# A change to a kernel

A Trainium2 kernel in Tile for eight cores. Each change is traced through the code before it is run; then its result is given, and at the end why.

## The inputs

From the reference program:

~~~python
D_MODEL = 2048
BATCH = 1
SEQ = 256
DEPTH = 2
GRID_W = 64
CTX_LEN = 256
HEAD_DIM = 128
BLOCK = 128
ROPE_THETA = 10000.0
EPS = 1e-6
NEG_INF = -1e30
A_HEADS = 8
A_KV_HEADS = 2
A_GROUP = A_HEADS // A_KV_HEADS
WINDOW = 128
A_WIDTH = A_HEADS * HEAD_DIM
A_KV = A_KV_HEADS * HEAD_DIM
B_WIDTH = 1024
HYENA_ORDER = 2
HYENA_BANDS = 16
HYENA_EMB = 1 + 2 * HYENA_BANDS
HYENA_HID = 64
SHORT_CONV = 3
DECAY_TARGET = 1e-2
DECAY_MAX = abs(math.log(DECAY_TARGET)) / 0.3
DECAY_MIN = abs(math.log(DECAY_TARGET)) / 1.5
C_HEADS = 8
C_KV_HEADS = 2
C_GROUP = C_HEADS // C_KV_HEADS
C_WIDTH = C_HEADS * HEAD_DIM
C_KV = C_KV_HEADS * HEAD_DIM
M_HEADS = 8
Q_LORA = 512
KV_LORA = 256
NOPE_DIM = 128
ROPE_DIM = 64
V_DIM = 128
QK_DIM = NOPE_DIM + ROPE_DIM
M_WIDTH = M_HEADS * V_DIM
BRANCH = A_WIDTH + B_WIDTH
EVEN_SPLIT = (A_WIDTH, A_KV, A_KV, 3 * B_WIDTH, BRANCH)
ODD_SPLIT = (C_WIDTH, C_KV, C_KV, Q_LORA, KV_LORA, ROPE_DIM, BRANCH)
EVEN_IN = sum(EVEN_SPLIT)
~~~

The reference program's inputs, by name, type and shape, before any split over the cores:

~~~text
x: bfloat16 [1, 256, 2048]
c: bfloat16 [1, 2048]
ctx: bfloat16 [1, 256, 2048]
c_ctx: bfloat16 [2048]
ada_w: bfloat16 [2, 2048, 6144]
ada_b: bfloat16 [2, 6144]
norm_g: bfloat16 [2, 2048]
w_out: bfloat16 [2, 2048, 2048]
ev_w_in: bfloat16 [1, 2048, 6656]
ev_qn_g: bfloat16 [1, 128]
ev_kn_g: bfloat16 [1, 128]
ev_sink: bfloat16 [1, 8]
ev_conv_w: bfloat16 [1, 3, 3072]
ev_conv_b: bfloat16 [1, 3072]
hy_w1: bfloat16 [1, 33, 64]
hy_b1: bfloat16 [1, 64]
hy_f1: bfloat16 [1, 64]
hy_w2: bfloat16 [1, 64, 64]
hy_b2: bfloat16 [1, 64]
hy_f2: bfloat16 [1, 64]
hy_w3: bfloat16 [1, 64, 4096]
hy_bias: bfloat16 [1, 2, 1024]
od_w_in: bfloat16 [1, 2048, 4416]
od_qn_g: bfloat16 [1, 128]
od_kn_g: bfloat16 [1, 128]
od_cq_g: bfloat16 [1, 512]
od_ckv_g: bfloat16 [1, 256]
od_wuq: bfloat16 [1, 512, 1536]
od_wukv: bfloat16 [1, 256, 2048]
od_mq_g: bfloat16 [1, 192]
od_mk_g: bfloat16 [1, 192]
~~~

## The kernel

This version passes the check below. Parts that the changes do not touch are left out, as marked.

~~~python
import math
import numpy as np
import ml_dtypes
import concourse.bass as bass
from concourse import mybir
from concourse.libnrt import PhysicalAddress
from concourse.replica_groups import get_dma_mask_from_physical, logical_to_physical_core_id
BF = mybir.dt.bfloat16
F32 = mybir.dt.float32
FR = mybir.dt.float32r
ALU = mybir.AluOpType
ACT = mybir.ActivationFunctionType
AX = mybir.AxisListType
CB = ("core_a", "core_b", "hbm")
G8 = [list(range(8))]
EPS = 1e-6
L = 256
def input_shard_spec():
    return {
        "w_out": (None, None, CB),
        "od_wuq": (None, None, CB),
        "od_wukv": (None, None, CB),
        "ev_sink": (None, CB),
    }
def _tables():
    t = {}
    def rope(n_rot):
        pos = np.arange(L)
        row, col = (pos // 64).astype(np.float32), (pos % 64).astype(np.float32)
        nf = n_rot // 4
        inv = (10000.0 ** (-np.arange(nf, dtype=np.float32) / nf)).astype(np.float32)
        ang = np.concatenate([row[:, None] * inv, col[:, None] * inv], -1).astype(np.float32)
        c, s = np.cos(ang).T, np.sin(ang).T
        return np.stack([np.concatenate([c, c], 0), np.concatenate([s, s], 0)], 1).astype(np.float32)
# ... lines 35 to 40 left out
    def perm(n):
        h = n // 2
        p = np.zeros((n, n), np.float32)
        for d in range(h):
            p[d, d + h] = -1.0
            p[d + h, d] = 1.0
        return p.T.copy()
# ... lines 48 to 76 left out
def kernel(tc, ins, outs):
    nc = tc.nc
    V, S, P, T, DQ = nc.vector, nc.scalar, nc.gpsimd, nc.tensor, nc.sync
# ... lines 80 to 84 left out
    with es:
# ... lines 86 to 88 left out
        def next_phase(name):
            if phase[0] is not None:
                phase[0].__exit__(None, None, None)
            phase[0] = tc.sbuf_pool(name=name, bufs=1, reuse_waits="tile") if name else None
            if name:
                phase[1] = phase[0].__enter__()
# ... lines 95 to 98 left out
        def acc(shape=(128, 512), dt=F32):
            return accp.tile(list(shape), dt, name="acc", tag="acc")
        def misc(shape=(128, 512), dt=F32):
            return mp.tile(list(shape), dt, name="misc", tag="misc")
        def mm(out, lhsT, rhs, start, stop):
            T.matmul(out, lhsT, rhs, start=start, stop=stop)
        def warm(n):
            pw = misc()
            for i in range(n):
                mm(pw[:], wo0[0][:, 0, 0:128], wo0[0][:, 0:2, :].rearrange("p a n -> p (a n)"), True, True)
        def tmp(shape, dt, tag, bufs=None):
            return phase[1].tile(list(shape), dt, name=tag, tag=tag, bufs=bufs)
        I32 = mybir.dt.int32
        def weave(*gs):
            gs = list(gs)
            while gs:
                for g in list(gs):
                    if next(g, gs) is gs:
                        gs.remove(g)
        def rsqrt_g(dst, src, scale, n, p=128, its=2):
            if scale is None:
                x = src
            else:
                x = tmp((128, n), F32, f"rsx{n}", 2)[0:p]
                yield V.tensor_scalar(x, src, scale, EPS, op0=ALU.mult, op1=ALU.add)
# ... lines 124 to 132 left out
        def rsqrt(*a, **k):
            weave(rsqrt_g(*a, **k))
        def gathers(items):
            with tc.collective(replica_groups=G8, shared_outs=[d for d, _ in items], sems=len(items)) as cc:
                for i, (d, s) in enumerate(items):
                    cc.remote_dma_broadcast_einops(d, s, remote_sem=cc.sems[i], repeat="R p f -> S p R f")
                for i, (d, s) in enumerate(items):
                    cc.wait_inc(cc.sems[i], 16, acquire=[d])
        EN = mybir.EngineType
# ... lines 142 to 145 left out
        def after(dst, src):
            DQ.dma_start(out=dst[0:1, 0, 0:2], in_=src[0:1, 0, 0:2])
        hv = cp.tile([4, 64], BF, name="hv")
# ... lines 149 to 159 left out
        ident = cp.tile([128, 128], F32, name="ident")
        DQ.dma_start(out=ident[:], in_=tabs["ident"][:, :])
        adaw = {}
        def load_ada(l, part, hold=False):
            w = wp.tile([128, 16, 256], BF, name=f"ada{l}{part}", tag="ada", bufs=2)
            if hold:
                V.tensor_copy(w[0:1, 0, 0:4], ss[0:1, :])
            DQ.dma_start(out=w[:], in_=ins["ada_w"][l].rearrange("(k p) n -> p k n", p=128)[:, :, ds(pid * 256 + part * 2048, 256)])
            adaw[l, part] = w
        vb = cp.tile([32, 128], BF, name="vb")
        V.memset(vb[:], 0.0)
        ones_m = cp.tile([128, 128], F32, name="ones_m")
        V.memset(ones_m[:], 1.0)
        ones128 = cp.tile([128, 128], FR, name="ones128")
        V.tensor_scalar(ones128[:], ones_m[:], 1.0 / 128, None, op0=ALU.mult)
        ones1 = cp.tile([128, 128], FR, name="ones1")
        V.tensor_copy(ones1[:], ones_m[:])
        onesb = cp.tile([128, 128], BF, name="onesb")
        V.memset(onesb[:], 1.0)
        ss = cp.tile([128, 4], F32, name="ss")
# ... lines 180 to 182 left out
        identb = cp.tile([128, 128], BF, name="identb")
        crow = cp.tile([32, 128], BF, name="crow")
        P.dma_start(out=crow[0:16, :], in_=ins["c"][0].rearrange("(k p) -> k p", p=128))
        P.dma_start(out=crow[16:32, :], in_=ins["c_ctx"][:].rearrange("(k p) -> k p", p=128))
        va = cp.tile([8, 256], BF, name="va")
        P.dma_start(out=va[0:6, :], in_=ins["ada_b"].rearrange("l (t n) -> (l t) n", t=3)[:, ds(pid * 256, 256)])
        P.dma_start(out=va[6:8, :], in_=ins["norm_g"][:, ds(pid * 256, 256)])
        load_ada(0, 1)
        rows = {}
        def vrow(name, src, n, w=128):
            r = sum(x[1] for x in rows.values())
            rows[name] = (r, n)
            DQ.dma_start(out=vb[r:r + n, 0:w], in_=src)
        wev = ins["ev_w_in"][0].rearrange("(k p) n -> p k n", p=128)
        W0 = {}
        def w4(name, shape=(128, 16, 128)):
            return wp.tile(list(shape), BF, name=name, tag="w4", bufs=6)
        def load_w0(name, off, hold=None):
            w = w4("w0" + name)
            if hold is not None:
                after(w, hold)
            DQ.dma_start(out=w[:], in_=wev[:, :, ds(off, 128)])
            W0[name] = w
        HYO = 1536
# ... lines 207 to 224 left out
        U0 = {(c, hl): wp.tile([128, 8, 512], BF, name=f"U0{c}{hl}", tag="u0" + "abcd"[2 * c + hl]) for c in range(2) for hl in range(2)}
        wod = ins["od_w_in"][0].rearrange("(k p) n -> p k n", p=128)
        w1a = [wp.tile([128, 4, 1024], BF, name=f"w1a{i}") for i in range(2)]
        def load_w1a(i):
            if i > 1:
                w1a.append(wp.tile([128, 4, 1024], BF, name=f"w1a{i}", tag=f"ob{i - 2}"))
            DQ.dma_start(out=w1a[i][:], in_=wod[:, 4 * i:4 * i + 4, 1024:2048])
        def w0tail():
# ... lines 233 to 239 left out
            DQ.dma_start(out=idft[:].bitcast(F32), in_=tabs["idft"][:, :, :])
            load_w0("gb", pid * 128 + 5632)
            load_w0("k", kvh * 128 + 1024)
            load_w0("v", kvh * 128 + 1280)
# ... lines 244 to 265 left out
        R = {"wo0": []}
        w1r = wp.tile([128, 16, 320], BF, name="w1r", tag="w1r")
        wuq = wp.tile([128, 4, 192], BF, name="wuq")
        wukv = wp.tile([128, 2, 256], BF, name="wukv")
        perm64 = cp.tile([64, 64], F32, name="perm64")
        r128o = cp.tile([128, 2, 32], F32, name="r128o")
        r64o = cp.tile([64, 2, 32], F32, name="r64o")
        r64 = cp.tile([64, 2, 256], F32, name="r64")
        dft = wp.tile([128, 2, 512], FR, name="dft", tag="dft")
        idft = wp.tile([128, 4, 256], FR, name="idft", tag="idft")
        r128x = cp.tile([128, 2, 128], F32, name="r128x")
        perm = cp.tile([128, 128], F32, name="perm")
        r128 = cp.tile([128, 2, 256], F32, name="r128")
        sink = cp.tile([128, 1], BF, name="sink")
        mask = cp.tile([128, 2, 256], BF, name="mask")
        def stat_gather(ssl, name):
            SG = cp.tile([128, 8, 4], F32, name="SG" + name)
            gathers([(SG[:], ssl)])
            tot = cp.tile([128, 4], F32, name="tot" + name)
            V.tensor_reduce(tot[:], SG[:].rearrange("p r i -> p i r"), axis=AX.X, op=ALU.add)
            r = cp.tile([128, 4], F32, name="rst" + name)
            rsqrt(r[:], tot[:], 1.0 / 2048, 4)
            return r
        def rows_bc(r, n=4, out=None):
            pb = out if out is not None else misc((128, 512))
            for i in range(n):
                dh = tmp((128, 128), BF, "rdh", 4)
                S.activation(dh[:], identb[:], ACT.Copy, scale=r[:, i:i + 1])
                dl = tmp((128, 128), BF, "rdl", 4)
                V.scalar_tensor_tensor(dl[:], identb[:], r[:, i:i + 1], dh[:], op0=ALU.mult, op1=ALU.subtract)
                mm(pb[:, i * 128:(i + 1) * 128], onesb[:], dh[:], True, False)
                mm(pb[:, i * 128:(i + 1) * 128], onesb[:], dl[:], False, True)
            return pb
# ... lines 299 to 303 left out
        scb = cp.tile([128, 2, 2, 16], BF, name="scb")
        V.tensor_copy(scb[:, 0].rearrange("p s k -> p (s k)"), cs[:])
        V.tensor_tensor(scb[:, 1].rearrange("p s k -> p (s k)"), cs[:], scb[:, 0].rearrange("p s k -> p (s k)"), op=ALU.subtract)
        xown = cp.tile([128, 2, 512], BF, name="xown")
# ... lines 308 to 323 left out
        def ada(l, part):
            ada_post(l, part, ada_mm(l, part))
        def ada_mm(l, part, pa=None):
            pa = misc((128, 2, 2, 2)) if pa is None else pa
            for c in range(2):
                for k in range(16):
                    mm(pa[:, c], adaw[l, part][:, k, c * 128:(c + 1) * 128], scb[:, :, :, k], k == 0, k == 15)
            return pa
        def ada_post(l, part, pa):
            s = tmp((128, 2, 2), F32, "adas", 2)
            r = cp.tile([128, 2, 2], F32, name=f"adar{l}{part}")
            V.tensor_copy(s[:], pa[:, :, 1, :])
            for c in range(2):
                V.scalar_tensor_tensor(r[:, c, :], pa[:, c, 0, :], vaT[:, c, 3 * l + part:3 * l + part + 1], s[:, c, :], op0=ALU.add, op1=ALU.add)
            if part == 1:
                for c in range(2):
                    V.tensor_scalar(r[:, c, :], r[:, c, :], 1.0, vaT[:, c, 6 + l:7 + l], op0=ALU.add, op1=ALU.mult)
            adar[l, part] = r
        TWO_PI = 2 * math.pi
# ... lines 343 to 345 left out
        MAGIC = 12582912.0
        def sin_layer(ps, bi, fi):
            a = tmp((64, 256), F32, "sina")
            V.tensor_scalar(a[:], ps, hvT[:, bi:bi + 1], hvT[:, fi:fi + 1], op0=ALU.add, op1=ALU.mult)
            n = tmp((64, 256), F32, "sinn")
            V.tensor_scalar(n[:], a[:], 1.0 / TWO_PI, MAGIC, op0=ALU.mult, op1=ALU.add)
            V.tensor_scalar(n[:], n[:], MAGIC, None, op0=ALU.subtract)
            for cc_ in (C1, C2, C3):
                V.scalar_tensor_tensor(a[:], n[:], -cc_, a[:], op0=ALU.mult, op1=ALU.add)
            V.tensor_scalar(a[:], a[:], 3.1415925, -3.1415925, op0=ALU.min, op1=ALU.max)
            h = tmp((64, 256), F32, "sinh", 2)
            S.activation(h[:], a[:], ACT.Sin)
            return h
        SG = cp.tile([128, 8, 4], F32, name="SG0")
        gathers([(SG[:], ss[:])])
        vaT = cp.tile([128, 2, 8], F32, name="vaT")
        hvT = cp.tile([64, 4], F32, name="hvT")
        hw1f = tmp((33, 64), F32, "hw1f")
        hw2f = tmp((64, 64), F32, "hw2f")
        def warm0(n):
            pw = misc()
            for _ in range(n):
                mm(pw[:], xo[:, 0, 0:128], xo[:, 0:2, :].rearrange("p a n -> p (a n)"), True, True)
        xa = tmp((128, 2, 512), F32, "xa")
        tot = cp.tile([128, 4], F32, name="tot0")
        rst = cp.tile([128, 4], F32, name="rst0")
        def fill_x():
            yield
            yield
            yield V.tensor_copy(hw1f[:], hw1[:])
            yield V.tensor_copy(hvT[:], phv)
            yield V.tensor_copy(hw2f[:], hw2[:])
            yield V.tensor_copy(vaT[:], pva)
            yield ada_post(0, 1, pa01)
# ... lines 380 to 393 left out
        for i in range(4):
            if i % 2 == 0:
                S.activation(dhl[:, 1, i, :], identb[:], ACT.Copy, scale=rl0[:, i:i + 1])
            else:
                V.tensor_scalar(dhl[:, 1, i, :], identb[:], rl0[:, i:i + 1], None, op0=ALU.mult)
        for h in range(2):
# ... lines 400 to 422 left out
        def utile():
            return [up.tile([128, 2, 2, 128], F32, name=f"u{i}", tag=f"u{i}") for i in range(2)]
        PIECES = [(c, hl) for c in range(2) for hl in range(2)]
        def piece(ps, nm, pi, last=3, first=0, r0=0, r1=8):
            c, hl = PIECES[pi]
            for R in range(r0, r1):
                mm(ps[:], W0[nm][:, 2 * R + c, :], U0[c, hl][:, R, :], pi == first and R == 0, pi == last and R == 7)
# ... lines 430 to 468 left out
        vbT = cp.tile([128, 32], F32, name="vbT")
        V.tensor_copy(vbT[:], pvb[:])
        def vec(name, i=0, n=128):
            c = rows[name][0] + i
            return vbT[0:n, c:c + 1]
        def conv3(ps, si, o=None):
            taps = [vec("cw", 3 * j + si) for j in range(3)]
            o = o if o is not None else tmp((128, 2, 256), F32, f"cv{si}")
            pv = ps[:].rearrange("p (s t) -> p s t", s=2)
            S.activation(o[:], pv, ACT.Identity, scale=taps[1], bias=vec("cb", si))
            V.scalar_tensor_tensor(o[:, :, 1:256], pv[:, :, 0:255], taps[0], o[:, :, 1:256], op0=ALU.mult, op1=ALU.add)
            V.scalar_tensor_tensor(o[:, :, 0:255], pv[:, :, 1:256], taps[2], o[:, :, 0:255], op0=ALU.mult, op1=ALU.add)
            return o
        z = conv3(pz, 2, wp.tile([128, 2, 256], F32, name="cvz", tag="oa"))
        piece(px2, "x2", 0)
        pk = utile()
        for ft in range(4):
            for c in range(2):
                mm(pk[ft // 2][:, ft % 2], dft[:, c, ft * 128:(ft + 1) * 128], sd[:, c, 0 if ft < 2 else 1], c == 0, c == 1)
        pny = misc((128, 2, 128))
        for c in range(2):
            mm(pny[:], dft[:, c, 256:384], sd[:, c, 0], c == 0, c == 1)
        KA = cp.tile([128, 2, 2, 128], F32, name="KA")
        KB = cp.tile([128, 2, 2, 128], F32, name="KB")
        KD = cp.tile([128, 2, 2, 128], F32, name="KD")
# ... lines 494 to 500 left out
        def lc_tr(zt):
            pzt = misc((128, 2, 2, 128))
            for c in range(2):
                for s in range(2):
                    T.transpose(pzt[:, c, s, :], zt[:, s, c * 128:(c + 1) * 128], ident[:])
            zT = tmp((128, 2, 256), FR, "zT")
            S.copy(zT[:], pzt[:].rearrange("p c s n -> p c (s n)"))
            return zT
        def lc_dft(zT, order):
# ... lines 510 to 513 left out
            Y = tmp((128, 4, 2, 128), FR, "Y")
# ... lines 515 to 526 left out
        def lc_inv(Y, zt, order, xm, zname):
            py = misc((128, 2, 256))
            for s in range(2):
                for fc in range(4):
                    mm(py[:, s], Y[:, fc, s, :], idft[:, fc, :], fc == 0, fc == 3)
            zn = tmp((128, 2, 256), F32, zname)
            V.scalar_tensor_tensor(zn[:], zt[:], vec("hb", order), py[:], op0=ALU.mult, op1=ALU.add)
            V.tensor_tensor(zn[:], zn[:], xm, op=ALU.mult)
            return zn
        def tokss(ps, n, d, r_name, its=2):
            sq = tmp((128, 512), FR, "sq")
            S.activation(sq[0:d, 0:n], ps, ACT.Square)
            pss = misc((128, 4, 2))
            for i in range(n // 128):
                mm(pss[:, i, :], sq[0:d, i * 128:(i + 1) * 128], ones1[0:d, 0:2], True, True)
            r = tmp((128, 4), F32, r_name)
            rsqrt(r[:, 0:n // 128], pss[:, 0:n // 128, 0], 1.0 / d, n // 128, its=its)
            return r
        def gained(ps, g, n, d=128):
            o = tmp((128, 512), F32, "hq", 2)
            S.activation(o[0:d, 0:n], ps, ACT.Copy, scale=g)
            return o
        def headnorm(ps, g, n, d=128):
            r = tokss(ps, n, d, "hnr")
            o = gained(ps, g, n, d)
            pb = rows_bc(r, n // 128)
            V.tensor_tensor(o[0:d, 0:n], o[0:d, 0:n], pb[0:d, 0:n], op=ALU.mult)
            return o
        def rope(o, n, tab, pm, d=128):
            pr = misc((128, 512))
            mm(pr[0:d, 0:n], pm, o[0:d, 0:n], True, True)
            m = tmp((128, 256), F32, "ropem")
            V.tensor_tensor(m[0:d, 0:n], pr[0:d, 0:n], tab[:, 1, :], op=ALU.mult)
            m2 = tmp((128, 256), F32, "ropem2")
            V.tensor_tensor(m2[0:d, 0:n], o[0:d, 0:n], tab[:, 0, :], op=ALU.mult)
            V.tensor_tensor(o[0:d, 0:n], m2[0:d, 0:n], m[0:d, 0:n], op=ALU.add)
        def split(dst, src):
            S.copy(dst[0], src)
            V.tensor_tensor(dst[1], src, dst[0], op=ALU.subtract)
        def gate(ps, n=512, tag="gate"):
            th = tmp((128, n), F32, "gth")
            S.activation(th[:, 0:n], ps, ACT.Tanh, scale=0.5)
            g = tmp((128, n), F32, tag)
            V.scalar_tensor_tensor(g[:, 0:n], th[:, 0:n], 1.0, ps, op0=ALU.add, op1=ALU.mult)
            return g
        x1 = conv3(px1, 0)
# ... lines 573 to 575 left out
        Y = lc_dft(zT, 0)
        piece(px2, "x2", 3)
        piece(pgb, "gb", 0)
        x2 = conv3(px2, 1)
        z2 = lc_inv(Y, z, 0, x1[:], "z2")
        piece(pgb, "gb", 1)
        zT = lc_tr(z2)
        piece(pgb, "gb", 2)
        Y = lc_dft(zT, 1)
        piece(pgb, "gb", 3)
        gb = gate(pgb[:], tag="gateb")
        xg = tmp((128, 2, 256), F32, "xg")
        V.scalar_tensor_tensor(xg[:].rearrange("p s t -> p (s t)"), x2[:].rearrange("p s t -> p (s t)"), 0.5, gb[:], op0=ALU.mult, op1=ALU.mult)
        pkk = acc((128, 128))
        pvo = acc((128, 128))
# ... lines 591 to 604 left out
        OB = [wp.tile([128, 8, 512], BF, name=f"OB{i}", tag=f"ob{i}") for i in range(2)]
        KVG0 = wp.tile([128, 8, 384], BF, name="KVG0", tag="oa")
# ... lines 607 to 640 left out
        qsc = cp.tile([128, 4], F32, name="qsc")
# ... lines 642 to 645 left out
        nsk = cp.tile([128, 2], F32, name="nsk")
# ... lines 647 to 652 left out
        def pga0(r0, r1):
            for R in range(r0, r1):
                mm(pga[:], W0["ga"][:, 2 * R, :], U0[0, 0][:, R, :], R == 0, False)
# ... lines 656 to 671 left out
        PASS = ((0, 0), (0, 1), (1, 0))
        def sm_max(ps, nk, nr, snk=None):
            m = tmp((128, 1), F32, "sm_m", 4)
            V.tensor_reduce(m[:], ps[:, 0:nk], axis=AX.X, op=ALU.max)
            nm = tmp((128, 1), F32, "sm_nm", 4)
            if snk is not None:
                V.tensor_scalar(nm[:], m[:], nr, snk[:, 1:2], op0=ALU.mult, op1=ALU.min)
            else:
                V.tensor_scalar(nm[:], m[:], nr, None, op0=ALU.mult)
            return nm
        def sm_exp(ps, nk, nm, r, snk=None):
            e = tmp((128, 512), BF, "sm_e", 3)
            zs = tmp((128, 2), F32, "sm_z", 4)
            S.activation(e[:, 0:nk], ps[:, 0:nk], ACT.Exp, bias=nm[:], scale=r, accum_out=zs[:, 0:1])
            if snk is not None:
                S.activation(zs[:, 1:2], snk[:, 0:1], ACT.Exp, bias=nm[:])
            return e, zs
        def sm_diag(zs, snk=None):
            if snk is not None:
                V.tensor_tensor(zs[:, 0:1], zs[:, 0:1], zs[:, 1:2], op=ALU.add)
            rz = tmp((128, 1), F32, "sm_rz", 4)
            V.reciprocal(rz[:], zs[:, 0:1])
            dg = tmp((128, 128), BF, "sm_dg", 4)
            V.tensor_scalar(dg[:], identb[:], rz[:], 0.5, op0=ALU.mult, op1=ALU.mult)
            return dg
        def softmax(ps, nk, nr, r, snk=None):
            e, zs = sm_exp(ps, nk, sm_max(ps, nk, nr, snk), r, snk)
            return e, sm_diag(zs, snk)
        def av(e, dg, nk, oT, q0, vch):
            pp = misc((128, 512))
            n = nk // 128
            for c in range(n):
                mm(pp[:, c * 128:(c + 1) * 128], e[:, c * 128:(c + 1) * 128], dg[:], True, True)
            pT = tmp((128, 512), BF, "sm_pT", 2)
            V.tensor_copy(pT[:, 0:nk], pp[:, 0:nk])
            for c in range(n):
                mm(oT[:, q0:q0 + 128], vch(c), pT[:, c * 128:(c + 1) * 128], c == 0, c == n - 1)
        nrq0 = tmp((128, 4), F32, "nrq0")
        V.tensor_scalar(nrq0[:], rq0[:, 0:4], -1.0, None, op0=ALU.mult)
        def score0(qt):
            lat = qt < 2
            nk, k0 = (512, 0) if lat else (256, 256)
            ps = up.tile([128, 512], F32, name="ps", tag=f"u{qt % 2}") if qt != 2 else acc()
            for n_, (a, b) in enumerate(PASS):
                mm(ps[:, 0:nk], qhl[:, a, qt * 128:(qt + 1) * 128], khl[:, b, k0:512], n_ == 0, n_ == 2 and not lat)
            if lat:
                mm(ps[:, 0:256], identb[:], mask[:, qt, :], False, True)
            return ps
        NK0 = (512, 512, 256, 256)
        def max0(ps, qt):
            return sm_max(ps, NK0[qt], nrq0[:, qt:qt + 1], nsk)
        def exp0(ps, nm, qt):
            return sm_exp(ps, NK0[qt], nm, rq0[:, qt:qt + 1], nsk)
        def av0(e, dg, qt):
            av(e, dg, NK0[qt], po, qt * 128, (lambda c: v0[:, c, :]) if qt < 2 else (lambda c: v0[:, 2 + c, :]))
        pys = [acc((128, 2, 256)), acc((128, 2, 256))]
        def wout0(c, ob_, w, first, last, ss_=(0, 1), t0=0, r0=0, r1=8):
            for R in range(r0, r1):
                for s in ss_:
                    mm(pys[s][:, c, :], w[:, R, c * 128:(c + 1) * 128], ob_[:, R, s * 256 - t0:s * 256 - t0 + 256], first and c == 0 and R == 0, last and c == 1 and R == 7)
        def pT0_of(qt):
            e, zs = ez[qt]
            n = NK0[qt] // 128
            pp = misc((128, 512))
            for c in range(n):
                mm(pp[:, c * 128:(c + 1) * 128], e[:, c * 128:(c + 1) * 128], dgs[qt][:], True, True)
            pT = tmp((128, 512), BF, "sm_pT", 2)
            (S.copy if qt % 2 else V.tensor_copy)(pT[:, 0:n * 128], pp[:, 0:n * 128])
            return pT
        def av0(pT, qt):
            n, c0 = NK0[qt] // 128, 0 if qt < 2 else 2
            for c in range(n):
                mm(po[qt // 2][:, qt % 2 * 128:qt % 2 * 128 + 128], v0[:, c0 + c, :], pT[:, c * 128:(c + 1) * 128], c == 0, c == n - 1)
        nms, ez, dgs, pTs = [], [], [], []
        sp = [score0(qt) for qt in range(3)]
# ... lines 747 to 757 left out
        gA = cp.tile([128, 2, 2], F32, name="gA")
        xA = wp.tile([128, 2, 512], F32, name="xA", tag="u0b")
        th = tmp((128, 512), F32, "gth")
        pTs.append(pT0_of(0))
        sp.append(score0(3))
        wout0(0, OB[0], wo0[1], True, False, r0=3, r1=5)
        S.activation(th[:], pga[:], ACT.Tanh, scale=0.5)
        pTs.append(pT0_of(1))
        wout0(0, OB[0], wo0[1], True, False, r0=5)
# ... lines 767 to 769 left out
        po[0] = up.tile([128, 256], F32, name="po0", tag="u0")
# ... lines 771 to 773 left out
        ga = tmp((128, 512), F32, "gatea")
        V.scalar_tensor_tensor(ga[:], th[:], 1.0, pga[:], op0=ALU.add, op1=ALU.mult)
        oa = [tmp((128, 256), BF, f"oa{s}") for s in range(2)]
        OA = [wp.tile([128, 8, 256], BF, name=f"OA{s}", tag="oa" if s == 0 else "idft") for s in range(2)]
        B1 = cp.tile([128, 8, 2, 4], BF, name="B1")
# ... lines 779 to 804 left out
        w1a.append(wp.tile([128, 4, 1024], BF, name="w1a2", tag="ob0"))
# ... lines 806 to 809 left out
        def load_w1g(h):
            DQ.dma_start(out=w1g[h][:], in_=wod[:, :, ds(pid * 128 + 2368 + 1024 * h, 128)])
        wo1 = [w4(f"wo1{i}", (128, 8, 256)) for i in range(2)]
        def load_wo1(i):
            DQ.dma_start(out=wo1[i][:], in_=ins["w_out"][1].rearrange("(k p) n -> p k n", p=128)[:, 8 * i:8 * i + 8, :])
        pbias = up.tile([128, 14, 4], F32, name="pbias", tag="u0")
        V.memset(pbias[64:128, 2, :], 0.0)
        next_phase("p3")
        def w1col(k, off, w):
            return w1a[k // 4][:, k % 4, off:off + w] if off < 1024 else w1r[:, k, off - 1024:off - 1024 + w]
        TOFF = [(1024, 128), (1152, 128), (512, 128), (640, 128), (768, 128), (896, 128), (0, 128), (128, 128), (1280, 64), (256, 128), (384, 128)]
        def bias_mm(ps, wk, w):
            for k in range(16):
                mm(ps, wk(k), B1[:, k // 2, k % 2, :], k == 0, k == 15)
        hs = wp.tile([128, 2, 512], F32, name="hs", tag="ada", bufs=2)
        sq1 = wp.tile([128, 2, 512], FR, name="sq1", tag="idft")
        ha = wp.tile([128, 2, 512], F32, name="ha", tag="ada", bufs=2)
        ut = wp.tile([128, 8, 2, 2, 2, 32], BF, name="ut", tag="u0d")
        ul = [tmp((128, 2, 256), BF, f"ul{i}") for i in range(2)]
        Utok = wp.tile([128, 8, 256], BF, name="Utok", tag="dft")
        UG = [wp.tile([128, 8, 512], BF, name=f"UG{i}", tag="u0" + "ca"[i]) for i in range(2)]
        SG1 = cp.tile([128, 8, 4], F32, name="SG1")
        Bg = cp.tile([128, 8, 4], F32, name="Bg")
        ss1 = cp.tile([128, 4], F32, name="ss1")
        cctx = tc.collective(replica_groups=G8, shared_outs=[Utok[:], SG1[:], UG[0][:], UG[1][:], Bg[:]], sems=5)
        cc = cctx.__enter__()
        SL = [slice(0, 256), slice(256, 512)]
# ... lines 837 to 852 left out
        def wm(k):
            if k % 6 == 5:
                mm(pw[:], wo0[0][:, 0, 0:128], wo0[0][:, 0:2, :].rearrange("p a n -> p (a n)"), True, True)
# ... lines 856 to 892 left out
        UT = Utok[:].rearrange("p r (c h x) -> p r c h x", c=2, h=2)
        def tproj(ps, ti, n=64, hl=2):
            off, w = TOFF[ti]
            for h in range(hl):
                for k in range(16):
                    mm(ps, w1col(k, off, w), UT[:, k // 2, k % 2, h, 0:n], h == 0 and k == 0, h == hl - 1 and k == 15)
# ... lines 899 to 901 left out
        tot1 = cp.tile([128, 4], F32, name="tot1")
        V.tensor_reduce(tot1[:], SG1[:].rearrange("p r i -> p i r"), axis=AX.X, op=ALU.add)
        rst1 = cp.tile([128, 4], F32, name="rst1")
# ... lines 905 to 912 left out
        pown = up.tile([128, 2, 32], F32, name="pown", tag="u1")
# ... lines 914 to 916 left out
        def bc_f32(pb, r, n, p=128, w=128):
            for i in range(n):
                d = tmp((128, 128), F32, "bcd", 6)
                if i % 2 == 0:
                    S.activation(d[0:p, 0:w], ident[0:p, 0:w], ACT.Copy, scale=r[:, i:i + 1])
                else:
                    V.tensor_scalar(d[0:p, 0:w], ident[0:p, 0:w], r[:, i:i + 1], None, op0=ALU.mult)
                mm(pb[:, i * w:(i + 1) * w], ones_m[0:p, :], d[0:p, 0:w], True, True)
            return pb
        for a in range(2, 4):
            tproj(pmq[:, a, :], 2 + a, 32)
        def scaled(*a, **k):
            out = []
            for _ in scaled_g(out, *a, **k):
                pass
            return out[0]
        def scaled_g(out, ps, ti, na, p=128, lat=False, tag="t"):
            n = 32 if lat else 64
            t = tmp((128, na, n), F32, tag)
            out.append(t)
            r = rown[0:p, 0, :] if lat else rown[0:p].rearrange("p s t -> p (s t)")
            yield V.tensor_tensor(t[0:p], ps, r.unsqueeze(1).to_broadcast([p, na, n]), op=ALU.mult)
            if lat:
                yield V.tensor_tensor(t[0:p], t[0:p], bias[0:p, ti:ti + na, 0:1].to_broadcast([p, na, n]), op=ALU.add)
            else:
                tv = t[0:p].rearrange("p a (s t) -> p a s t", s=2)
                yield V.tensor_tensor(tv, tv, bias[0:p, ti:ti + na, :].unsqueeze(3).to_broadcast([p, na, 2, 32]), op=ALU.add)
        def sqr(t, p, na, n, tag):
            q = tmp((128, na, n), FR, tag)
            S.activation(q[0:p], t[0:p], ACT.Square)
            return q
        def colsum(ps, q, p, idx, n):
            for j, a in enumerate(idx):
                mm(ps, q[0:p, a, 0:n], ones1[0:p, 0:2], j == 0, j == len(idx) - 1)
# ... lines 951 to 960 left out
        psa = misc((64, 2, 2))
        colsum(psa[:, 0, :], qmkv, 128, range(2), 64)
        colsum(psa[0:32, 1, :], qmq, 128, range(4), 32)
        tproj(pk1[:, 1, :], 7)
        pmr = acc((128, 64))
        tproj(pmr[0:64, :], 8)
        xa_ = tmp((64, 2), F32, "xa_")
        V.memset(xa_[:], 1.0)
        V.tensor_scalar(xa_[:, 0:1], psa[:, 0, 0:1], 1.0 / 256, EPS, op0=ALU.mult, op1=ALU.add)
        V.tensor_scalar(xa_[0:32, 1:2], psa[0:32, 1, 0:1], 1.0 / 512, EPS, op0=ALU.mult, op1=ALU.add)
        ra = tmp((64, 2), F32, "ra")
        otk = []
        def fill_k():
            for _ in range(4):
                yield
            yield from scaled_g(otk, pk1[:], 0, 2, tag="tk")
        weave(rsqrt_g(ra[:], xa_[:], None, 2, p=64), fill_k())
        tk = otk[0]
        pa12 = up.tile([128, 2, 2, 2], F32, name="pa12", tag="u0")
        def pa12_mm(c):
            for k in range(16):
                mm(pa12[:, c], ada12[c][:, k, :], scb[:, :, :, k], k == 0, k == 15)
        pa12_mm(0)
        pba = misc((128, 96))
        bc_f32(pba, ra, 1, 64, 64)
        da = tmp((64, 32), F32, "da")
        V.tensor_scalar(da[0:32, :], ident[0:32, 0:32], ra[0:32, 1:2], None, op0=ALU.mult)
        mm(pba[:, 64:96], ones_m[0:32, :], da[0:32, :], True, True)
        qk = sqr(tk, 128, 2, 64, "qk")
        tmr = scaled(pmr[0:64, :].unsqueeze(1), 10, 1, p=64, tag="tmr")
        qmr_ = sqr(tmr, 64, 1, 64, "qmr_")
        psb = misc((64, 3, 2))
        for a in range(2):
            colsum(psb[:, a, :], qk, 128, [a], 64)
        colsum(psb[:, 2, :], qmr_, 64, [0], 64)
        pmv = up.tile([128, 2, 64], F32, name="pmv", tag="u1")
        for a in range(2):
            tproj(pmv[:, a, :], 9 + a, hl=1)
        V.tensor_tensor(tmkv[:], tmkvg[:], pba[:, 0:64].unsqueeze(1).to_broadcast([128, 2, 64]), op=ALU.mult)
        S.copy(mkv_v[:, :, 0, :], tmkv[:])
        V.tensor_tensor(tmq[:], tmqg[:], pba[:, 64:96].unsqueeze(1).to_broadcast([128, 4, 32]), op=ALU.mult)
        S.copy(mq_v[:, :, 0, :], tmq[:])
        KVa = wp.tile([128, 8, 512], BF, name="KVa", tag="u0b")
        KVb = wp.tile([128, 8, 512], BF, name="KVb", tag="u0d")
        cctx = tc.collective(replica_groups=G8, shared_outs=[KVa[:], KVb[:]], sems=2)
        cc = cctx.__enter__()
        dr = [tmp((128, 128), F32, f"bcr{i}") for i in range(2)]
        for i in range(2):
            S.activation(dr[i][:], ident[:], ACT.Copy, scale=rst1[:, i:i + 1])
        xb_ = tmp((64, 3), F32, "xb_")
        V.tensor_scalar(xb_[:, 0:2], psb[:, 0:2, 0], 1.0 / 128, EPS, op0=ALU.mult, op1=ALU.add)
        V.tensor_scalar(xb_[:, 2:3], psb[:, 2, 0:1], 1.0 / 64, EPS, op0=ALU.mult, op1=ALU.add)
        rbb = tmp((64, 3), F32, "rbb")
        def fill_a():
            yield V.tensor_tensor(mkv_v[:, :, 1, :], tmkv[:], mkv_v[:, :, 0, :], op=ALU.subtract)
            yield V.tensor_tensor(mq_v[:, :, 1, :], tmq[:], mq_v[:, :, 0, :], op=ALU.subtract)
            cc.remote_dma_broadcast_einops(KVa[:], KSa[:], remote_sem=cc.sems[0], repeat="R p f -> S p R f")
            V.tensor_copy(w1g[0][0:1, 0, 0:2], KSa[0:1, 0:2])
            load_w1g(0)
            tv_ = tmp((128, 2, 64), F32, "tv")
            yield V.tensor_tensor(tv_[:], pmv[:], rown[:].rearrange("p s t -> p (s t)").unsqueeze(1).to_broadcast([128, 2, 64]), op=ALU.mult)
            yield
            yield V.tensor_tensor(vs_v[:].rearrange("p a (s t) -> p a s t", s=2), tv_[:].rearrange("p a (s t) -> p a s t", s=2), bias[:, 2:4, :].unsqueeze(3).to_broadcast([128, 2, 2, 32]), op=ALU.add)
        weave(rsqrt_g(rbb[:], xb_[:], None, 3, p=64), fill_a())
        ugr = lambda k, h: UG[h][:, k // 2, (k % 2) * 256:(k % 2) * 256 + 256]
        pq1 = acc()
        bias_mm(pq1[:, 256:260], lambda k: w1q[:, k, :], 128)
        nq = [0]
        def q1mm(n):
            for k in range(nq[0], nq[0] + n):
                mm(pq1[:, 0:256], w1q[:, k % 16, :], ugr(k % 16, k // 16), k == 0, k == 31)
            nq[0] += n
        q1mm(12)
        h1r = wp.tile([128, 2, 256], F32, name="h1r", tag="ada", bufs=2)
        phr = misc((128, 2, 256))
        for a in range(2):
            for c in range(2):
                T.transpose(phr[:, a, c * 128:(c + 1) * 128], hs[:, c, a * 128:(a + 1) * 128], ident[:])
        pbb = misc((128, 3, 64))
        bc_f32(pbb[:].rearrange("p a t -> p (a t)"), rbb, 3, 64, 64)
        S.copy(h1r[:], phr[:])
        V.scalar_tensor_tensor(tk[:], tk[:], vec("ok"), pbb[:, 0:2, :], op0=ALU.mult, op1=ALU.mult)
        V.scalar_tensor_tensor(tmr[0:64], tmr[0:64], vec("mkr", 0, 64), pbb[0:64, 2:3, :], op0=ALU.mult, op1=ALU.mult)
        tl = tmp((128, 2, 32), F32, "tl")
        V.tensor_copy(tl[:], tk[:, :, 0:32])
        q1mm(4)
        pa12_mm(1)
        prk1 = misc((128, 3, 32))
        mm(prk1[:, 0:2, :], perm[:], tl[:], True, True)
        mm(prk1[0:64, 2, :], perm64[:], tmr[0:64, 0, 0:32], True, True)
        V.tensor_tensor(tk[:, :, 0:32], tl[:], r128o[:, 0:1, :].to_broadcast([128, 2, 32]), op=ALU.mult)
        rm = tmp((128, 2, 32), F32, "rm")
        rm2 = tmp((64, 2, 32), F32, "rm2")
        V.tensor_tensor(rm2[:, 1, :], tmr[0:64, 0, 0:32], r64o[:, 0, :], op=ALU.mult)
        ada_post(1, 2, pa12)
        gd = tmp((128, 2, 128), F32, "rdiag", 1)
        for c in range(2):
            S.activation(gd[:, c, :], ones_m[:], ACT.Copy, scale=adar[1, 2][:, c, 0:1])
        V.tensor_tensor(rm[:], prk1[:, 0:2, :], r128o[:, 1:2, :].to_broadcast([128, 2, 32]), op=ALU.mult)
        V.tensor_tensor(rm2[:, 0, :], prk1[0:64, 2, :], r64o[:, 1, :], op=ALU.mult)
        V.tensor_tensor(tk[:, :, 0:32], tk[:, :, 0:32], rm[:], op=ALU.add)
        V.tensor_tensor(tmr[0:64, 0, 0:32], rm2[:, 0, :], rm2[:, 1, :], op=ALU.add)
        split((ks_v[:, :, 0, :], ks_v[:, :, 1, :]), tk[:])
        S.copy(mkr_v[64:128, 0, :], tmr[0:64, 0, :])
        split((mkr_v[0:64, 0, :], mkr_v[0:64, 1, :]), tmr[0:64, 0, :])
        cc.remote_dma_broadcast_einops(KVb[:], KSb[:], remote_sem=cc.sems[1], repeat="R p f -> S p R f")
        for i, d in enumerate((KVa[:], KVb[:])):
            cc.wait_inc(cc.sems[i], 16, acquire=[d])
        cctx.__exit__(None, None, None)
        V.tensor_copy(w1g[1][0:1, 0, 0:2], KSb[0:1, 0:2])
        load_w1g(1)
        load_wo1(0)
        load_wo1(1)
        def mqg(a, h):
            o = 256 + 64 * a + 32 * h
            return KVa[:, :, o:o + 32]
        def mkvg(a, h):
            o = 128 * a + 64 * h
            return KVa[:, :, o:o + 64]
        def krg(h):
            return KVb[0:64, :, 384 + 64 * h:448 + 64 * h]
        pg1 = [None, None]
        def gproj(h, k0, k1_):
            if k0 == 0:
                pg1[h] = acc()
                bias_mm(pg1[h][:, 256:260], lambda k: w1g[h][:, k, :], 128)
            for k in range(k0, k1_):
                mm(pg1[h][:, 0:256], w1g[h][:, k, :], ugr(k, 0), k == 0, k == 15)
        gb1 = tmp((128, 3, 2), F32, "gb1")
        pkn = acc()
        for a in range(2):
            for h in range(2):
                mm(pkn[:], wukv[:, a, 0:128], mkvg(a, h), a == 0 and h == 0, a == 1 and h == 1)
        pqn = up.tile([128, 512], F32, name="pqn", tag="u0")
        for a in range(4):
            for h in range(2):
                mm(pqn[:, 0:256], wuq[:, a, 0:128], mqg(a, h), a == 0 and h == 0, a == 3 and h == 1)
        pqr = up.tile([128, 512], F32, name="pqr", tag="u1")
        for a in range(4):
            for h in range(2):
                mm(pqr[0:64, 0:256], wuq[:, a, 128:192], mqg(a, h), a == 0 and h == 0, a == 3 and h == 1)
        skn = tmp((128, 512), FR, "sq")
        S.activation(skn[:], pkn[:], ACT.Square)
        sqn = tmp((128, 256), FR, "sq_n")
        sqr_ = tmp((64, 256), FR, "sq_r")
        qmr = tmp((64, 256), F32, "qmr")
        S.activation(sqn[:], pqn[:, 0:256], ACT.Square)
        S.activation(sqr_[:], pqr[0:64, 0:256], ACT.Square)
        S.activation(qmr[:], pqr[0:64, 0:256], ACT.Copy, scale=qsc[0:64, 3:4])
        q1mm(6)
        psm = misc((128, 8, 2))
        for i in range(4):
            mm(psm[:, i, :], skn[:, i * 128:(i + 1) * 128], ones1[:, 0:2], True, True)
        for i in range(2):
            mm(psm[:, 4 + i, :], sqn[:, i * 128:(i + 1) * 128], ones1[:, 0:2], True, True)
        for i in range(2):
            mm(psm[:, 6 + i, :], sqr_[:, i * 128:(i + 1) * 128], ones1[0:64, 0:2], True, True)
        prr = pqr[:, 256:512]
        mm(prr[0:64, :], perm64[:], qmr[:], True, True)
        rb1 = misc()
        for i in range(2):
            mm(rb1[:, i * 128:(i + 1) * 128], ones_m[:], dr[i][:], True, True)
        rbS = tmp((128, 256), F32, "rbS")
        S.copy(rbS[:], rb1[:, 0:256])
        q1mm(10)
        grow = tmp((128, 256), F32, "grow")
        pg = misc((128, 256))
        for c in range(2):
            mm(pg[:, c * 128:(c + 1) * 128], gd[:, c, :], ident[:], True, True)
        k1 = wp.tile([128, 2, 8, 64], BF, name="k1", tag="ob0")
        KG = KVb[:, :, 0:256].rearrange("p r (a f) -> p r a f", a=2)
        P.tensor_copy(k1[:].rearrange("p h r t -> p r h t"), KG[:, :, ds(kvh, 1), :].rearrange("p r o (h t) -> p r (o h) t", h=2))
        v1T = tmp((128, 8, 64), BF, "v1T")
        VG = KVb[:, :, 256:384].rearrange("p r (a t) -> p r a t", a=2)
        P.tensor_copy(v1T[:], VG[:, :, ds(kvh, 1), :].rearrange("p r o t -> p r (o t)"))
        mkvh = wp.tile([128, 2, 512], BF, name="mkvh", tag="ob1")
        for a in range(2):
            P.tensor_copy(mkvh[:, a, :].rearrange("p (r t) -> p r t", r=8), mkvg(a, 0))
        xm_ = tmp((128, 8), F32, "xm_")
        rmm = tmp((128, 8), F32, "rmm")
        V.tensor_scalar(xm_[:, 0:6], psm[:, 0:6, 0], 1.0 / 128, EPS, op0=ALU.mult, op1=ALU.add)
        V.tensor_scalar(xm_[:, 6:8], psm[:, 6:8, 0], 1.0 / 64, EPS, op0=ALU.mult, op1=ALU.add)
        kmn = wp.tile([128, 512], F32, name="kmn", tag="w1a0")
        qmnhl = tmp((128, 2, 256), BF, "qmnhl")
        qmrhl = tmp((128, 256), BF, "qmrhl")
        S.activation(kmn[:], pkn[:], ACT.Copy, scale=vec("mkn"))
        S.activation(qmnhl[:, 0, :], pqn[:, 0:256], ACT.Copy, scale=qsc[:, 2:3])
        S.copy(grow[:], pg[:])
        g1 = [None, None]
        def ggate(h):
            gb = tmp((128, 2), F32, "gb1h", 2)
            V.tensor_copy(gb[:, 0:1], pg1[h][:, 258:259])
            V.tensor_tensor(gb[:, 1:2], pg1[h][:, 256:257], gb[:, 0:1], op=ALU.add)
            yield V.tensor_scalar(gb[:, 0:1], gb[:, 1:2], 0.5, None, op0=ALU.mult)
            t = tmp((128, 256), F32, "tg", 2)
            yield V.tensor_tensor(t[:], pg1[h][:, 0:256], rbS[:, 0:256], op=ALU.mult)
            th = tmp((128, 256), F32, "gth2", 2)
            yield S.activation(th[:], t[:], ACT.Tanh, scale=0.5, bias=gb[:, 0:1])
            g1[h] = tmp((128, 256), F32, f"gate1{h}")
            c0 = 128 * h
            if h == 1:
                yield t, gb, th
            yield V.tensor_scalar(g1[h][:, c0:256], t[:, c0:256], gb[:, 1:2], None, op0=ALU.add)
            yield V.scalar_tensor_tensor(g1[h][:, c0:256], th[:, c0:256], 1.0, g1[h][:, c0:256], op0=ALU.add, op1=ALU.mult)
        def score_c(qt):
            qs = slice(qt * 128, (qt + 1) * 128)
            ps = acc()
            for n_, (a, b) in enumerate(PASS):
                mm(ps[:], q1hl[:, a, qs], k1[:, b].rearrange("p r t -> p (r t)"), n_ == 0, n_ == 2)
            return ps
        tq = tmp((128, 256), F32, "tq")
        q1hl = tmp((128, 2, 256), BF, "q1hl")
        sq_q = tmp((128, 256), FR, "sq_q")
        q1 = tmp((128, 512), F32, "hq", 2)
        def fill_q():
            m3 = tmp((128, 256), F32, "ropem2")
            yield V.tensor_tensor(m3[0:64], qmr[:], r64[:, 0, :], op=ALU.mult)
            m4 = tmp((128, 256), F32, "ropem")
            yield
            yield V.tensor_tensor(m4[0:64], prr[0:64, 0:256], r64[:, 1, :], op=ALU.mult)
            yield
            yield V.tensor_tensor(qmr[:], m3[0:64], m4[0:64], op=ALU.add)
        nr = tmp((128, 4), F32, "nr")
        weave(rsqrt_g(rmm[:], xm_[:], None, 8), fill_q())
        V.tensor_copy(gb1[:, 2, 0:1], pq1[:, 258:259])
        V.tensor_tensor(tq[:], pq1[:, 0:256], rbS[:, 0:256], op=ALU.mult)
        V.tensor_tensor(gb1[:, 2, 1:2], pq1[:, 256:257], gb1[:, 2, 0:1], op=ALU.add)
        V.tensor_scalar(tq[:], tq[:], gb1[:, 2, 1:2], None, op0=ALU.add)
        S.activation(q1[:, 0:256], tq[:], ACT.Copy, scale=qsc[:, 1:2])
        S.activation(sq_q[:], tq[:], ACT.Square)
        gproj(0, 0, 8)
        prq = misc((128, 512))
        psq = misc((128, 2, 2))
        mm(prq[:, 0:256], perm[:], q1[:, 0:256], True, True)
        for i in range(2):
            mm(psq[:, i, :], sq_q[:, i * 128:(i + 1) * 128], ones1[:, 0:2], True, True)
        pvm = acc((128, 4, 128))
        for c in range(4):
            for a in range(2):
                mm(pvm[:, c, :], mkvh[:, a, c * 128:(c + 1) * 128], wukv[:, a, 128:256], a == 0, a == 1)
        rr = tmp((128, 2), F32, "rr")
        V.scalar_tensor_tensor(rr[:], xm_[:, 4:6], -2.0, rmm[:, 4:6], op0=ALU.mult, op1=ALU.mult)
        V.tensor_scalar(nr[:, 2:4], rmm[:, 4:6], -1.0, None, op0=ALU.mult)
        V.tensor_tensor(rr[:], rr[:], rmm[:, 6:8], op=ALU.mult)
        dk, dq = [], []
        for r_, n_, dl_ in ((rmm, 4, dk), (rr, 2, dq)):
            for i in range(n_):
                d = tmp((128, 128), F32, "bcd", 6)
                dl_.append(d)
                if i % 2 == 0:
                    S.activation(d[:], ident[:], ACT.Copy, scale=r_[:, i:i + 1])
                else:
                    V.tensor_scalar(d[:], ident[:], r_[:, i:i + 1], None, op0=ALU.mult)
        m2 = tmp((128, 256), F32, "ropem2")
        V.scalar_tensor_tensor(qmnhl[:, 1, :], pqn[:, 0:256], qsc[:, 2:3], qmnhl[:, 0, :], op0=ALU.mult, op1=ALU.subtract)
        V.tensor_tensor(m2[:], q1[:, 0:256], r128[:, 0, :], op=ALU.mult)
        m = tmp((128, 256), F32, "ropem")
        rq1 = tmp((128, 2), F32, "rq1")
        rq1_chain = rsqrt_g(rq1[:], psq[:, 0:2, 0], 1.0 / 128, 2)
        vm = tmp((128, 4, 128), BF, "vm")
        S.copy(vm[:], pvm[:])
        pkb = up.tile([128, 512], F32, name="pkb", tag="u0")
        for i in range(4):
            mm(pkb[:, i * 128:(i + 1) * 128], ones_m[:], dk[i][:], True, True)
        pqb = up.tile([128, 512], F32, name="pqb", tag="u1")
        for i in range(2):
            mm(pqb[:, i * 128:(i + 1) * 128], ones_m[:], dq[i][:], True, True)
        def fill_b():
            yield V.tensor_tensor(m[:], prq[:, 0:256], r128[:, 1, :], op=ALU.mult)
            yield
            yield V.tensor_tensor(q1[:, 0:256], m2[:], m[:], op=ALU.add)
            S.copy(q1hl[:, 0, :], q1[:, 0:256])
            yield
            yield
            yield V.tensor_tensor(q1hl[:, 1, :], q1[:, 0:256], q1hl[:, 0, :], op=ALU.subtract)
            yield V.tensor_tensor(kmn[:], kmn[:], pkb[:], op=ALU.mult)
            S.copy(kmnhl[:, 0, :], kmn[:])
            yield V.tensor_tensor(qmr[:], qmr[:], pqb[0:64, 0:256], op=ALU.mult)
            S.copy(qmrhl[0:64, :], qmr[:])
            yield
            P.tensor_tensor(kmnhl[:, 1, :], kmn[:], kmnhl[:, 0, :], op=ALU.subtract)
            yield
            yield V.tensor_tensor(qmrhl[64:128, :], qmr[:], qmrhl[0:64, :], op=ALU.subtract)
        kmnhl = tmp((128, 2, 512), BF, "kmnhl")
        weave(rq1_chain, fill_b())
        for w in wo1:
            P.tensor_tensor(w[:], w[:], grow[:].rearrange("p (o n) -> p o n", o=1).to_broadcast([128, 8, 256]), op=ALU.mult)
        FO = [wp.tile([128, 8, 256], BF, name=f"FO{a}", tag="u0" + "ca"[a]) for a in range(2)]
        V.tensor_scalar(nr[:, 0:2], rq1[:], -1.0, None, op0=ALU.mult)
        def score_m(qt):
            qs = slice(qt * 128, (qt + 1) * 128)
            ps = up.tile([128, 512], F32, name="psm", tag=f"u{qt}")
            for n_, (a, b) in enumerate(PASS):
                mm(ps[:], qmnhl[:, a, qs], kmnhl[:, b, :], n_ == 0, False)
            mm(ps[:], qmrhl[:, qs], KVb[:, :, 448:512], False, False)
            mm(ps[:], qmrhl[:, qs], KVb[:, :, 384:448], False, True)
            return ps
        def pT_mm(e, dg):
            pp = misc((128, 512))
            for c in range(4):
                mm(pp[:, c * 128:(c + 1) * 128], e[:, c * 128:(c + 1) * 128], dg[:], True, True)
            return pp
        def pT_cp(pp, on_act):
            pT = tmp((128, 512), BF, "sm_pT", 2)
            (S.copy if on_act else V.tensor_copy)(pT[:], pp[:])
            return pT
        def pT_of(e, dg, on_act):
            return pT_cp(pT_mm(e, dg), on_act)
        def av1(pT, oT, q0, v):
            for c in range(4):
                mm(oT[:, q0:q0 + 128], v[:, c, :], pT[:, c * 128:(c + 1) * 128], c == 0, c == 3)
        gproj(0, 8, 16)
        sc = [score_c(0)]
        pvv = misc((128, 4, 128), BF)
        for c in range(4):
            T.transpose(pvv[:, c, :], v1T[:, 2 * c:2 * c + 2, :].rearrange("p r t -> p (r t)"), identb[:])
        sc.append(score_c(1))
        nmc, ezc = [], []
        nmc.append(sm_max(sc[0], 512, nr[:, 0:1]))
        ezc.append(sm_exp(sc[0], 512, nmc[0], rq1[:, 0:1]))
        gproj(1, 0, 4)
        sm_ = [score_m(0), score_m(1)]
        nmc.append(sm_max(sc[1], 512, nr[:, 1:2]))
        ezc.append(sm_exp(sc[1], 512, nmc[1], rq1[:, 1:2]))
        v1 = tmp((128, 4, 128), BF, "v1")
        S.copy(v1[:], pvv[:])
        dgc = [sm_diag(ezc[0][1])]
        g0, g1_ = ggate(0), ggate(1)
        for _ in range(3):
            next(g0)
        next(g1_)
        nmm = [sm_max(sm_[0], 512, nr[:, 2:3])]
        ezm = [sm_exp(sm_[0], 512, nmm[0], rmm[:, 4:5])]
        pT = pT_of(ezc[0][0], dgc[0], True)
        dgc.append(sm_diag(ezc[1][1]))
        next(g0)
        o1 = {(h, i): tmp((128, 128), BF, f"o1{h}{i}") for h in range(2) for i in range(2)}
        OG = {(h, i): wp.tile([128, 8, 128], BF, name=f"OG{h}{i}", tag=("oa", "w1a0", "idft", "w1r")[2 * h + i]) for h in range(2) for i in range(2)}
        cctx = tc.collective(replica_groups=G8, shared_outs=[t[:] for t in OG.values()], sems=4)
        cc = cctx.__enter__()
        def send_o(h, i, po):
            V.tensor_tensor(o1[h, i][:], po[:, 0:128], g1[h][:, i * 128:(i + 1) * 128], op=ALU.mult)
            share_o(h, i)
        def share_o(h, i):
            cc.remote_dma_broadcast_einops(OG[h, i][:], o1[h, i][:], remote_sem=cc.sems[2 * h + i], repeat="R p f -> S p R f")
        nmm.append(sm_max(sm_[1], 512, nr[:, 3:4]))
        ezm.append(sm_exp(sm_[1], 512, nmm[1], rmm[:, 5:6]))
        dgm = [sm_diag(ezm[0][1])]
        for _ in g0:
            pass
        pp2 = pT_mm(ezc[1][0], dgc[1])
        gproj(1, 4, 8)
        po1 = [acc(), acc()]
        av1(pT, po1[0], 0, v1)
        send_o(0, 0, po1[0])
        pT2 = pT_cp(pp2, True)
        gproj(1, 8, 12)
        pT = pT_of(ezm[0][0], dgm[0], True)
        gproj(1, 12, 16)
        dgm.append(sm_diag(ezm[1][1]))
        av1(pT2, po1[1], 0, v1)
        next(g1_)
        next(g1_)
        pT2 = pT_of(ezm[1][0], dgm[1], True)
        send_o(0, 1, po1[1])
        tg1, gb1_, th1 = next(g1_)
        po2 = [acc(), acc()]
        av1(pT, po2[0], 0, vm)
        ox = tmp((128, 128), F32, "ox")
        V.scalar_tensor_tensor(ox[:], tg1[:, 0:128], gb1_[:, 1:2], po2[0][:, 0:128], op0=ALU.add, op1=ALU.mult)
        V.scalar_tensor_tensor(o1[1, 0][:], th1[:, 0:128], 1.0, ox[:], op0=ALU.add, op1=ALU.mult)
        share_o(1, 0)
        for _ in g1_:
            pass
        def wait_o(h, i):
            cc.wait_inc(cc.sems[2 * h + i], 16, acquire=[OG[h, i][:]])
        def wo(h, a, R0=0, R1=8):
            for R in range(R0, R1):
                mm(pf[a][:, 0:256], OG[h, a][:, R, :], (wo1[0] if h == 0 else wo1[1])[:, R, :], h == 0 and R == 0, h == 1 and R == 7)
        fo = [tmp((128, 256), BF, f"fo{a}") for a in range(2)]
        pf = [acc(), acc()]
        wait_o(0, 0)
        wo(0, 0)
        av1(pT2, po2[1], 0, vm)
        send_o(1, 1, po2[1])
        for h, i in ((0, 1), (1, 0), (1, 1)):
            wait_o(h, i)
        cctx.__exit__(None, None, None)
        wo(0, 1, 0, 5)
        for a in range(2):
            if a == 1:
                wo(0, 1, 5, 8)
            wo(1, a)
            V.tensor_tensor(fo[a][:], pf[a][:, 0:256], h1r[:, a, :], op=ALU.add)
        with tc.collective(replica_groups=G8, shared_outs=[t[:] for t in FO], sems=2) as cc:
            for arm in tc.SwitchCoreId([EN.Pool, EN.SP]):
                rank, first, me = arm.logical % 8, arm.logical - arm.logical % 8, int(arm) % 128
                def phys(r):
                    return logical_to_physical_core_id(first + r, arm.node_id_4, trn_type="TRN2")
                def mask(r):
                    return get_dma_mask_from_physical(phys(r), phys(0))
                assert phys(rank) == me
                root = PhysicalAddress.from_phys(phys(0), node_id=arm.node_id_4)
                for a in range(2):
                    cc.remote_dma(FO[a][:, rank, :], fo[a][:], remote_sem=cc.sems[a], pid=root.pnc, routing_id=root.rid, dma_engine_mask=mask(rank))
                for a in range(2):
                    if rank == 0:
                        cc.wait_inc(cc.sems[a], sum(mask(r).bit_count() for r in range(8)), acquire=[FO[a][:]])
                        DQ.dma_start(out=outs[0][0, a * 128:(a + 1) * 128, :].rearrange("p (r n) -> p r n", r=8), in_=FO[a][:])
        man.__exit__(None, None, None)
        next_phase(None)
~~~

## The check

Each version is built for the chip and then run in the instruction-level simulator with its race detector on. The run must end, and the outputs must be finite and agree with the reference within bounds. A version can fail by a data race, a semaphore race, a deadlock, NaN or inf, wrong values, a read of memory that it has not written, or a refusal by the build. The simulator fills memory that was never written with NaN and refuses most reads of bytes that still belong to an earlier tile. Tile gives a tile its slot at its first write; tiles of one tag take their slots in the order in which the code first writes them, while other ready work may be reordered; a deadlock over slots is found when the kernel is built.

## Change 1, to the kernel above

~~~diff
--- before.py
+++ after.py
@@ -1160,8 +1160,9 @@
             c0 = 128 * h
             if h == 1:
                 yield t, gb, th
-            yield V.tensor_scalar(g1[h][:, c0:256], t[:, c0:256], gb[:, 1:2], None, op0=ALU.add)
-            yield V.scalar_tensor_tensor(g1[h][:, c0:256], th[:, c0:256], 1.0, g1[h][:, c0:256], op0=ALU.add, op1=ALU.mult)
+            E = P if h == 0 else V
+            yield E.tensor_scalar(g1[h][:, c0:256], t[:, c0:256], gb[:, 1:2], None, op0=ALU.add)
+            yield E.scalar_tensor_tensor(g1[h][:, c0:256], th[:, c0:256], 1.0, g1[h][:, c0:256], op0=ALU.add, op1=ALU.mult)
         def score_c(qt):
             qs = slice(qt * 128, (qt + 1) * 128)
             ps = acc()
@@ -1309,12 +1310,11 @@
         for _ in g0:
             pass
         pp2 = pT_mm(ezc[1][0], dgc[1])
-        gproj(1, 4, 8)
+        gproj(1, 4, 12)
         po1 = [acc(), acc()]
         av1(pT, po1[0], 0, v1)
         send_o(0, 0, po1[0])
         pT2 = pT_cp(pp2, True)
-        gproj(1, 8, 12)
         pT = pT_of(ezm[0][0], dgm[0], True)
         gproj(1, 12, 16)
         dgm.append(sm_diag(ezm[1][1]))
~~~

### Trace

1. Hunk by hunk.
 - `ggate`: a new local `E = P if h == 0 else V`. For h = 0 the `tensor_scalar` and `scalar_tensor_tensor` that build `g1[0]` move from VectorE to GpSimd. Buffers: `g1[0]` (tag `gate10`), `t` (`tg`, 2 slots), `gb` (`gb1h`, 2), `th` (`gth2`, 2). No shape changes.
 - Tail of p3: `gproj(1, 4, 8)` becomes `gproj(1, 4, 12)`, and the later `gproj(1, 8, 12)` goes. This touches `pg1[1]` (an `acc` bank), `w1g[1]` and `UG[0]`.

2. Which memory does GpSimd now touch? `t = tmp((128, 256), F32, "tg", 2)`, `th`, `gb` and `g1[h]` all come from `tmp`, that is from `phase[1].tile`, an `sbuf_pool`. PSUM is read only by the lines that stay: `V.tensor_copy(gb[:, 0:1], pg1[h][:, 258:259])`, the `V.tensor_tensor` for `gb[:, 1:2]`, and the one for `t`. The Trainium skill's PSUM page bars GpSimd from PSUM; no moved operand lies there.

3. Are the forms legal? `tensor_scalar` takes `t[:, 0:256]`, the pointer scalar `gb[:, 1:2]` of shape [128, 1], no second scalar, and op add. `scalar_tensor_tensor` takes `th[:, 0:256]`, the immediate 1.0 and `g1[0]`, all fp32 [128, 256]. All start at partition 0. The other GpSimd compute printed here is `P.tensor_copy` and `P.tensor_tensor`. The Trainium skill does not say whether GpSimd takes a pointer-scalar op or the three-input form. The operands break no stated rule, but this point stays open as a build risk.

4. Generator trips. For h = 0, `c0` = 0 and the `if h == 1` yield is skipped. `for _ in range(3): next(g0)` reaches the `gb` halving, then `t`, then Tanh. The later `next(g0)` traces the GpSimd `tensor_scalar`; `for _ in g0` traces `scalar_tensor_tensor` and ends. The count of yields is unchanged. For h = 1, `E` is V and the triple `t, gb, th` still comes out at the same `next(g1_)`. `E` is local to each generator, so neither affects the other.

5. Who writes what GpSimd reads? `gb[:, 1:2]` and `t` come from VectorE and `th` from ScalarE, all traced before the readers, so Tile gives the cross-engine waits. The second GpSimd op reads `g1[0]`, written by the first. The skill's GPSIMD page warns that consecutive Pool instructions do not order different cores; here both use partitions 0-127 at the same partition, so each core reads only its own output. The in-place write has identical element order for input and output.

6. Could another tile take these slots early? `tg`, `gb1h` and `gth2` have two slots each and exactly two users, h = 0 and h = 1. No third tile waits for a release. `gate10` has one user.

7. Consumer: `send_o(0, 0, po1[0])` multiplies `g1[0][:, 0:128]` on VectorE, and `send_o(0, 1, ...)` columns 128:256. Both follow the GpSimd writes in trace order, so they wait for them. `o1[0, 0]` then feeds the broadcast.

8. Can the GpSimd queue close a cycle? Ahead of the new ops stand `P.tensor_tensor` on `kmnhl[:, 1]` and the two `wo1` multiplications; these need `kmn`, `grow` and the `wo1` loads, none of which needs `g1[0]`. The new ops need `pg1[0]`, `rbS` and Tanh, none of which needs a broadcast of `OG`. The second op is traced inside the open `cctx`, before the first `share_o`, and waits on nothing remote from that collective. No cycle appears.

9. Shared port: GpSimd contends with VectorE here, by the skill's SBUF page an exclusive hold for one instruction. That delays, but does not alter data.

10. `gproj(1, ...)` trips. Ranges before: 0-3, 4-7, 8-11, 12-15. After: 0-3, 4-11, 12-15. k = 0 starts, k = 15 stops, each k once. `bias_mm` still runs at `k0 == 0` only, and columns 256:260 are complete before k = 0 clears bits, not data.

11. Does the move disturb `acc` slots? `pg1[1]` is first written at `gproj(1, 0, 4)`. The next first write is still `po1[0]`, then `po1[1]`, `po2[0]`, `pf[0]`, `po2[1]`. The order is unchanged, and `pg1[1]` keeps its bank until `g1_` reads it after k = 15.

12. Inputs of the earlier k = 8-11: `w1g[1]` is loaded by `load_w1g(1)` and already used at k = 0; `ugr(k, 0)` reads `UG[0]`, overwritten only when `FO[0]` (`u0c`) is written near the end. The `misc` order `pp2`, then the next `pT_of`, also stands.

13. Weighing: dataflow, slots and group counts close. The riskiest new access is GpSimd's `scalar_tensor_tensor` on `th` and `g1[0]`; the `tmp` lines put all its operands in SBUF. The forecast is a pass, with a build refusal of that instruction as the main remaining risk.

Verdict before the run: it passes the check (chance of passing: 64 in 100).

### Result

The version was refused by the build.

~~~text
ValueError: I-2365: Engine Pool is invalid for TensorScalarPtr instruction. Must be DVE. A scalar_tensor_tensor runs only on the Vector engine (DVE), and the compiler refuses the program. Use nc.vector.scalar_tensor_tensor
~~~

## Trying a fix

The message names `scalar_tensor_tensor`, built as TensorScalarPtr, on engine Pool, and says that it must be on DVE. Change 1 sets `E = P if h == 0 else V`, so the resumption of `g0` in `for _ in g0` issues `E.scalar_tensor_tensor` on GpSimd. Steps 3 and 13 left this form open as a build risk; the build refuses it. The operands and their memory are not at issue. `E.tensor_scalar`, one yield earlier, is not the instruction named. A repair must compute (th + 1.0) * g1 for h = 0 without this form. Two Pool instructions, an add of 1.0 in place in `th` and a `tensor_tensor` multiplication, keep the work where the change put it; moving the line back to VectorE would undo half of it. No other printed `scalar_tensor_tensor` is on GpSimd.

~~~diff
--- before.py
+++ after.py
@@ -1163,5 +1163,9 @@
             E = P if h == 0 else V
             yield E.tensor_scalar(g1[h][:, c0:256], t[:, c0:256], gb[:, 1:2], None, op0=ALU.add)
-            yield E.scalar_tensor_tensor(g1[h][:, c0:256], th[:, c0:256], 1.0, g1[h][:, c0:256], op0=ALU.add, op1=ALU.mult)
+            if h == 0:
+                yield P.tensor_scalar(th[:], th[:], 1.0, None, op0=ALU.add)
+                yield P.tensor_tensor(g1[h][:], th[:], g1[h][:], op=ALU.mult)
+            else:
+                yield V.scalar_tensor_tensor(g1[h][:, c0:256], th[:, c0:256], 1.0, g1[h][:, c0:256], op0=ALU.add, op1=ALU.mult)
         def score_c(qt):
             qs = slice(qt * 128, (qt + 1) * 128)
~~~

GpSimd no longer receives the refused form. The h = 0 generator gains one yield, which `for _ in g0` drains before `send_o(0, 0, po1[0])`. Its `th` has no later reader, and h = 1 still hands out an unchanged `th`. No tile is added, and all operands are fp32 in SBUF from partition 0. The remaining risk is a refusal of the pointer-scalar `tensor_scalar` on GpSimd that the first message hid, which seems small beside the closed fault. Chance of passing: 88 in 100.

The patched version passed the check.

The run confirms that GpSimd takes the `tensor_scalar` forms, with a [128, 1] scalar and with 1.0, and the `tensor_tensor` multiplication; the patched version was not run on a chip. The patch cures the fault and keeps on GpSimd both steps that change 1 moved there for h = 0, with one more instruction there and an added rewrite of `th`; the earlier steps of that gate stay on VectorE and ScalarE. The merged `gproj(1, 4, 12)` passed with the rest and was not tested alone.

## Why change 1 failed

Whether an engine has an instruction is a rule of its own, apart from the memory, dtype and shape of the operands; here it comes from the build's refusal. Before the change both calls in `ggate` were on V for either h, so the question did not arise. The passing run shows that the other moved op, the add of `gb[:, 1:2]`, was not at fault.

On a chip. The build refuses this version, so no program exists and nothing reaches a chip.

The trace in hindsight. Step 3 reached the exact instruction and left it open: "this point stays open as a build risk". Step 13 then ranked it only as the main remaining risk and forecast a pass, resting on "the `tmp` lines put all its operands in SBUF". Operand memory does not settle whether an engine has the instruction.

The printed kernel gave a hint, though not the rule: every `scalar_tensor_tensor` in it is on V, while GpSimd's printed compute is `P.tensor_copy` and `P.tensor_tensor`. Step 3 listed that GpSimd work but did not set it against the new form. It also treated the two moved ops as one doubt, where the build refuses one and the patched version keeps the other on P.

Step 10's ranges, 0-3, 4-11 and 12-15, recount correctly. Step 5's argument, that each core reads only its own output, carries over to the patched version, whose multiplication reads `g1[0]` and `th` as earlier Pool ops wrote them on the same partitions.

To carry over. When a change moves an instruction to GpSimd, check that the engine accepts that particular instruction, apart from checking that its operands lie in SBUF; `scalar_tensor_tensor` must stay on VectorE, while a `tensor_scalar` with a [P, 1] scalar was accepted on GpSimd here.
